# A change to a kernel

A Trainium2 kernel in Tile for eight cores. Each change is traced through the code before it is run; then its result is given, and at the end why.

## The inputs

From the reference program:

~~~python
D_MODEL = 1024
BATCH = 1
SEQ = 512
DEPTH = 2
D_FF = 2816
MLSTM_HEADS = 4
MLSTM_HEAD_DIM = 64
MLSTM_WIDTH = MLSTM_HEADS * MLSTM_HEAD_DIM
MLSTM_CHUNK = 64
SSM_HEADS = 8
SSM_HEAD_DIM = 64
SSM_WIDTH = SSM_HEADS * SSM_HEAD_DIM
SSM_STATE = 128
SSM_GROUPS = 2
SSM_CONV = 4
SSM_CONV_DIM = SSM_WIDTH + 2 * SSM_GROUPS * SSM_STATE
SSM_CHUNK = 128
DIFF_HEADS = 4
DIFF_QK_DIM = 32
DIFF_V_DIM = 64
DIFF_WIDTH = DIFF_HEADS * DIFF_V_DIM
Q_BLOCK = 128
REL_BUCKETS = 32
REL_MAX_DIST = 128
D_MIX = MLSTM_WIDTH + SSM_WIDTH + DIFF_WIDTH
IN_SPLIT_SIZES = (MLSTM_WIDTH, MLSTM_WIDTH, MLSTM_WIDTH, MLSTM_WIDTH, MLSTM_HEADS, MLSTM_HEADS,
                  SSM_WIDTH, SSM_CONV_DIM, SSM_HEADS,
                  2 * DIFF_HEADS * DIFF_QK_DIM, 2 * DIFF_HEADS * DIFF_QK_DIM, DIFF_WIDTH)
D_IN = sum(IN_SPLIT_SIZES)
NORM_EPS = 1e-6
kernel_name = 'hymba_style_mlstm_ssd_diffattn_macaron'
~~~

The reference program's inputs, by name, type and shape, before any split over the cores:

~~~text
x: bfloat16 [1, 512, 1024]
ffn1_norm_w: bfloat16 [2, 1024]
ffn1_w_gate: bfloat16 [2, 1024, 2816]
ffn1_w_up: bfloat16 [2, 1024, 2816]
ffn1_w_down: bfloat16 [2, 2816, 1024]
mix_norm_w: bfloat16 [2, 1024]
w_in: bfloat16 [2, 1024, 3344]
mlstm_gate_bias: bfloat16 [2, 2, 4]
mlstm_norm_w: bfloat16 [2, 256]
ssm_conv_w: bfloat16 [2, 4, 1024]
ssm_conv_b: bfloat16 [2, 1024]
ssm_dt_bias: bfloat16 [2, 8]
ssm_A_log: bfloat16 [2, 8]
ssm_D: bfloat16 [2, 8]
ssm_norm_w: bfloat16 [2, 512]
diff_q_norm_w: bfloat16 [2, 2, 32]
diff_k_norm_w: bfloat16 [2, 2, 32]
diff_lambda: bfloat16 [2, 4, 32]
diff_subln_w: bfloat16 [2, 64]
rel_bias: bfloat16 [32, 4]
w_out: bfloat16 [2, 1024, 1024]
ffn2_norm_w: bfloat16 [2, 1024]
ffn2_w_gate: bfloat16 [2, 1024, 2816]
ffn2_w_up: bfloat16 [2, 1024, 2816]
ffn2_w_down: bfloat16 [2, 2816, 1024]
~~~

## The kernel

This version passes the check below.

~~~python
import contextlib
import math
import ml_dtypes
import numpy as np
import concourse.bass as bass
from concourse import mybir
BF = mybir.dt.bfloat16
F32 = mybir.dt.float32
ACTF = mybir.ActivationFunctionType
OP = mybir.AluOpType
AX = mybir.AxisListType
ALL = ("core_a", "core_b", "hbm")
P = 128
NB = 4
NG = 2
nb = NB // NG
TT = nb * P
NK = 8
FF = 352
EPS = 1e-6
GROUPS = [list(range(8))]
def input_shard_spec():
    col3 = (None, None, ALL)
    return {
        "x": col3,
        "ffn1_w_gate": col3, "ffn1_w_up": col3, "ffn1_w_down": (None, ALL, None),
        "ffn2_w_gate": col3, "ffn2_w_up": col3, "ffn2_w_down": (None, ALL, None),
        "w_out": col3,
        "ffn1_norm_w": (None, ALL), "ffn2_norm_w": (None, ALL), "mix_norm_w": (None, ALL),
    }
def _t5_bucket(n):
    n = np.maximum(n, 0)
    nf = np.maximum(n, 1).astype(np.float32)
    large = 16 + (np.log(nf / np.float32(16)) / np.float32(math.log(128 / 16)) * np.float32(16)).astype(np.int32)
    large = np.minimum(large, 31)
    return np.where(n < 16, n, large)
def _consts():
    i = np.arange(P)
    ident = np.eye(P, dtype=np.float32)
    triu = (i[:, None] <= i[None, :]).astype(np.float32)
    lows = (i[:, None] > i[None, :]).astype(np.float32)
    ones = np.ones((P, P), np.float32)
    e127 = np.zeros((P, P), np.float32)
    e127[127, :] = 1
    cf = np.concatenate([ident, triu, lows, ones, e127], axis=1)
    neg = np.float32(-1e30)
    mask_st = np.where(i[:, None] > i[None, :], neg, 0).astype(np.float32)
    mask_ts = np.where(i[None, :] > i[:, None], neg, 0).astype(np.float32)
    flip = ident[::-1].copy()
    cb = np.concatenate([ident, flip, mask_st, mask_ts, ones], axis=1).astype(ml_dtypes.bfloat16)
    rel = 511 - np.arange(640)
    bk = _t5_bucket(rel)
    oh = np.zeros((64, 640), np.float32)
    for j, (r, b) in enumerate(zip(rel, bk)):
        if r >= 0:
            oh[b, j] = 1
        else:
            oh[32, j] = neg
    oh = oh.astype(ml_dtypes.bfloat16)
    sel = np.zeros((8, 10), np.float32)
    for c in range(8):
        sel[c, 0 if c < 4 else 1] = 1
        sel[c, 2 + 4 * (c // 4): 6 + 4 * (c // 4)] = 1
    return cf, cb, oh, sel
def kernel(tc, ins, outs):
    nc = tc.nc
    out = outs[0]
    cf_np, cb_np, oh_np, sel_np = _consts()
    cf_d = nc.inline_tensor(cf_np, name="constf")
    cb_d = nc.inline_tensor(cb_np, name="constb")
    oh_d = nc.inline_tensor(oh_np, name="conoh")
    sel_d = nc.inline_tensor(sel_np, name="consel")
    strip_d = nc.dram_tensor("strip_scratch", [1, 640], BF)
    V, S, T, G = nc.vector, nc.scalar, nc.tensor, nc.gpsimd
    SYNC = mybir.DependencyInfo(mybir.DependencyClass.Sync, mybir.DependencyReason.DATA)
    with contextlib.ExitStack() as es:
        wp = es.enter_context(tc.sbuf_pool(name="wp", bufs=1))
        cp = es.enter_context(tc.sbuf_pool(name="cp", bufs=1))
        wk = es.enter_context(tc.sbuf_pool(name="wk", bufs=2))
        pm = es.enter_context(tc.psum_pool(name="pm", bufs=8))
        def big(shape, name):
            return pm.tile(shape, F32, name=name, tag="big")
        def small(shape, dt, name):
            return pm.tile(shape, dt, name=name, tag="big")
        def work(shape, dt, name, bufs=2):
            return wk.tile(shape, dt, name=name, tag=name, bufs=bufs)
        c = nc.sync.partition_id()
        h = c % 4
        g2 = c // 4
        dma = nc.sync.dma_start
        cb = cp.tile([P, 5 * P], BF, name="cb")
        x0 = cp.tile([P, NB, P], BF, name="x0")
        nw_b = cp.tile([P, 3, 2], BF, name="nw_b")
        nwf = cp.tile([P, 6], F32, name="nwf")
        cf = cp.tile([P, 5 * P], F32, name="cf")
        identb = cb[:, 0:P]
        flipb = cb[:, P:2 * P]
        mask_st = cb[:, 2 * P:3 * P]
        mask_ts = cb[:, 3 * P:4 * P]
        onesb = cb[:, 4 * P:5 * P]
        identf = cf[:, 0:P]
        triu = cf[:, P:2 * P]
        lows = cf[:, 2 * P:3 * P]
        onesf = cf[:, 3 * P:4 * P]
        e127 = cf[:, 4 * P:5 * P]
        selt = cp.tile([P, 10], F32, name="selt")
        cwc = cp.tile([P, 3, 8], BF, name="cwc")
        cbr = cp.tile([1, 3, 2, P], BF, name="cbr")
        gbi = cp.tile([P, 2, 2], BF, name="gbi")
        dtb = cp.tile([P, 2], BF, name="dtb")
        alg = cp.tile([P, 2], BF, name="alg")
        dsk = cp.tile([P, 2], BF, name="dsk")
        lamt = cp.tile([P, 2, 4, 32], BF, name="lamt")
        qkw = cp.tile([64, 2, 2], BF, name="qkw")
        wyb = cp.tile([P, 2, 2], BF, name="wyb")
        rbt = cp.tile([64, 1], BF, name="rbt")
        oht = cp.tile([64, 640], BF, name="oht")
        W = {}
        def items_ffn(nm, l):
            wgu = wp.tile([P, NK, 2 * FF], BF, name=f"wgu_{nm}_{l}", tag="wgu", bufs=3)
            wd = wp.tile([P, 3, 1024], BF, name=f"wd_{nm}_{l}", tag="wd", bufs=3)
            W[nm, l] = (wgu, wd)
            wg = ins[nm + "_w_gate"][l].rearrange("(k p) n -> p k n", p=P)
            wu = ins[nm + "_w_up"][l].rearrange("(k p) n -> p k n", p=P)
            hk = NK // 2
            it = []
            for q in range(2):
                ks = slice(q * hk, (q + 1) * hk)
                it.append((wgu[:, ks, 0:FF], wg[:, ks, :]))
                it.append((wgu[:, ks, FF:2 * FF], wu[:, ks, :]))
            dn = ins[nm + "_w_down"][l]
            it.append((wd[:, 0:2, :], dn[0:256, :].rearrange("(j p) n -> p j n", p=P)))
            it.append((wd[0:96, 2, :], dn[256:352, :]))
            return it
        def items_mix(l):
            wa = wp.tile([P, NK, 512], BF, name=f"wa_{l}", tag="wa", bufs=1)
            wx = wp.tile([P, NK, 320], BF, name=f"wx_{l}", tag="wx", bufs=1)
            wgt = wp.tile([P, NK, 4], BF, name=f"wgt_{l}")
            wo = wp.tile([P, 8, P], BF, name=f"wo_{l}")
            W["m", l] = (wa, wx, wgt, wo)
            wi = ins["w_in"][l].rearrange("(k p) n -> p k n", p=P)
            it = []
            it.append((wx[:, :, 0:128], wi[:, :, bass.ds(2056 + g2 * 128, 128)]))
            it.append((wx[:, :, 128:256], wi[:, :, bass.ds(2312 + g2 * 128, 128)]))
            it.append((wx[:, :, 256:320], wi[:, :, bass.ds(1544 + c * 64, 64)]))
            for j, o in enumerate([1024 + h, 2568 + c, 1028 + h]):
                it.append((wgt[:, :, j:j + 1], wi[:, :, bass.ds(o, 1)]))
            offs = [2576 + h * 64, 2832 + h * 64, h * 64, 256 + h * 64, 512 + h * 64, 3088 + h * 64,
                    768 + h * 64, 1032 + c * 64]
            for j, o in enumerate(offs):
                it.append((wa[:, :, j * 64:(j + 1) * 64], wi[:, :, bass.ds(o, 64)]))
            wod = ins["w_out"][l]
            it.append((wo[0:64, 0:4, :], wod[0:256].rearrange("(r q) n -> q r n", q=64)))
            it.append((wo[0:64, 4:8, :], wod[768:1024].rearrange("(r q) n -> q r n", q=64)))
            it.append((wo[64:128, :, :], wod[256:768].rearrange("(r q) n -> q r n", q=64)))
            return it
        def items_small():
            it = [(selt[:], sel_d[bass.ds(c, 1), :].partition_broadcast(P))]
            cw = ins["ssm_conv_w"].rearrange("l k f -> f (l k)")
            cbv = ins["ssm_conv_b"]
            for i, (o, n) in enumerate([(512 + g2 * 128, 128), (768 + g2 * 128, 128), (c * 64, 64)]):
                it.append((cwc[0:n, i, :], cw[bass.ds(o, n), :]))
                it.append((cbr[:, i, :, 0:n], cbv[:, bass.ds(o, n)].unsqueeze(0)))
            gb = ins["mlstm_gate_bias"].rearrange("l a f -> (l a) f")
            it.append((gbi[:].rearrange("p l a -> p (l a)").unsqueeze(2), gb[:, bass.ds(h, 1)].partition_broadcast(P)))
            for t, nm in [(dtb, "ssm_dt_bias"), (alg, "ssm_A_log"), (dsk, "ssm_D")]:
                it.append((t[:].unsqueeze(2), ins[nm][:, bass.ds(c, 1)].partition_broadcast(P)))
            it.append((lamt[:].rearrange("p l a d -> p (l a d)"),
                       ins["diff_lambda"].rearrange("l a d -> (l a d)").unsqueeze(0).partition_broadcast(P)))
            it.append((qkw[:, 0, :], ins["diff_q_norm_w"].rearrange("l a b -> (a b) l")))
            it.append((qkw[:, 1, :], ins["diff_k_norm_w"].rearrange("l a b -> (a b) l")))
            it.append((wyb[0:64, 0, :], ins["mlstm_norm_w"][:, bass.ds(h * 64, 64)].rearrange("l f -> f l")))
            it.append((wyb[0:64, 1, :], ins["diff_subln_w"].rearrange("l f -> f l")))
            it.append((wyb[64:128, 0, :], ins["ssm_norm_w"][:, bass.ds(c * 64, 64)].rearrange("l f -> f l")))
            it.append((rbt[0:32, :], ins["rel_bias"][:, bass.ds(h, 1)]))
            it.append((oht[:], oh_d[:, :]))
            return it
        paced = []
        def issue(item, after=None):
            with nc.allow_non_contiguous_dma("parameter columns"):
                i = dma(out=item[0], in_=item[1])
            if after is not None:
                tc.add_manual_dep(i.ins, after.ins.name, SYNC, reason="pace the weight loads")
        def event(inst):
            if paced:
                for item in paced.pop(0)():
                    issue(item, inst)
        nwi = [(nw_b[:, j, :], ins[nm].rearrange("l f -> f l"))
               for j, nm in enumerate(["ffn1_norm_w", "mix_norm_w", "ffn2_norm_w"])]
        for it in [(x0[:], ins["x"][0].rearrange("(b p) f -> p b f", p=P)), (cb[:], cb_d[:, :])] + nwi:
            issue(it)
        first = items_ffn("ffn1", 0)
        for it in first[0:4]:
            issue(it)
        G.memset(cwc[64:128, 2, :], 0.0)
        G.memset(rbt[32:64, :], 1.0)
        mh = cp.tile([P, 8], F32, name="mh")
        G.memset(mh[:], -0.5)
        V.tensor_copy(nwf[:], nw_b[:].rearrange("p a l -> p (a l)"))
        resid = cp.tile([P, NB, P], F32, name="resid")
        dg = [cp.tile([P, 8, P], BF, name=f"dg{b}") for b in range(NB)]
        xgf = [cp.tile([P, 8, TT // 2 + nb], F32, name=f"xg{g}") for g in range(NG)]
        xg = [t[:].bitcast(BF) for t in xgf]
        yg = [cp.tile([P, 8, TT], BF, name=f"yg{g}") for g in range(NG)]
        sg = [cp.tile([P, 8, nb], F32, name=f"sg{g}") for g in range(NG)]
        xbc = cp.tile([P, 3, 3 + 512], BF, name="xbc")
        kdT = cp.tile([64, 512], BF, name="kdT")
        tmv = cp.tile([P, NB, 4, 65], BF, name="tmv")
        G.memset(xbc[:, :, 0:3], 0.0)
        for b in range(NB):
            G.memset(tmv[:, b, 2, 64:65], 1.0)
        nsem = 60
        shared = [t[:] for t in dg + xgf + yg + sg]
        cc = es.enter_context(tc.collective(replica_groups=GROUPS, shared_outs=shared, sems=nsem))
        semi = [0]
        def exchange(dst, src, **pat):
            sem = cc.sems[semi[0]]
            semi[0] += 1
            inc = cc.remote_dma_broadcast_einops(dst, src, remote_sem=sem, **pat)
            cc.wait_inc(sem, inc, acquire=[dst])
        def gather(dst, src):
            exchange(dst, src, repeat="R p f -> S p R f")
        prep = {}
        def prepare_shared():
            lp = small([1, 512], F32, "lp")
            line = cp.tile([1, 640], BF, name="line")
            T.matmul(lp[:], lhsT=rbt[:], rhs=oht[:, 0:512], start=True, stop=True)
            S.copy(line[:, 0:512], lp[:])
            lp2 = small([1, 128], F32, "lp2")
            T.matmul(lp2[:], lhsT=rbt[:], rhs=oht[:, 512:640], start=True, stop=True)
            S.copy(line[:, 512:640], lp2[:])
            dma(out=strip_d[:, :], in_=line[:])
            strip = cp.tile([P, 512], BF, name="strip")
            src = strip_d[0:1, 0:512]
            dma(out=strip[:], in_=bass.AP(src.tensor, src.offset, [[1, P], [1, 512]]))
            prep["strip"] = strip
            cw5 = cp.tile([P, 3, 8], BF, name="cw5")
            V.tensor_scalar(cw5[:], cwc[:], 0.5, None, OP.mult)
            V.tensor_scalar(cbr[:, 0:2], cbr[:, 0:2], 0.5, None, OP.mult)
            V.tensor_scalar(cbr[:, 2, :, 0:64], cbr[:, 2, :, 0:64], 0.5, None, OP.mult)
            lamp = cp.tile([P, 2, 2, 32], F32, name="lamp")
            for l in range(2):
                lam4 = lamt[:, l].rearrange("p (a b) d -> p a b d", a=2)
                V.tensor_tensor(lamp[:, l], lam4[:, :, 0, :], lam4[:, :, 1, :], OP.mult)
            ls = cp.tile([P, 2, 2], F32, name="ls")
            V.tensor_reduce(ls[:], lamp[:], AX.X, OP.add)
            S.activation(ls[:], ls[:], ACTF.Exp)
            nlam = cp.tile([P, 2], F32, name="nlam")
            an = cp.tile([P, 2, nb, 2], F32, name="an")
            G.memset(an[:], -1.0)
            sgn = cp.tile([P, nb, 2], F32, name="sgn")
            G.memset(sgn[:], -1.0)
            G.memset(sgn[:, :, 0:1], 1.0)
            ea = cp.tile([P, 2], F32, name="eal")
            S.activation(ea[:], alg[:], ACTF.Exp)
            bias3 = cp.tile([P, 2, nb, 3], F32, name="bias3")
            dskf = cp.tile([P, 2], F32, name="dskf")
            V.tensor_copy(dskf[:], dsk[:])
            qkf = cp.tile([64, 2, 2], F32, name="qkf")
            V.tensor_scalar(qkf[:, 0, :], qkw[:, 0, :], 32 ** -0.5, None, OP.mult)
            V.tensor_copy(qkf[:, 1, :], qkw[:, 1, :])
            wy = cp.tile([P, 2, 2], F32, name="wy")
            V.tensor_copy(wy[64:128, 0, :], wyb[64:128, 0, :])
            for l in range(2):
                lam_init = 0.8 - 0.6 * math.exp(-0.3 * l)
                V.scalar_tensor_tensor(nlam[:, l:l + 1], ls[:, l, 1:2], -lam_init, ls[:, l, 0:1], OP.add, OP.subtract)
                for j in range(nb):
                    V.tensor_scalar(an[:, l, j, 0:1], ea[:, l:l + 1], -1.0, None, OP.mult)
                    V.tensor_copy(bias3[:, l, j, 0:1], gbi[:, l, 0:1])
                    V.tensor_copy(bias3[:, l, j, 1:2], dtb[:, l:l + 1])
                    V.tensor_copy(bias3[:, l, j, 2:3], gbi[:, l, 1:2])
                V.tensor_tensor(wy[0:64, 0, l:l + 1], wyb[0:64, 0, l:l + 1], selt[0:64, 0:1], OP.mult)
                V.scalar_tensor_tensor(wy[0:64, 1, l:l + 1], wyb[0:64, 1, l:l + 1], 1.0 - lam_init, selt[0:64, 1:2], OP.mult, OP.mult)
                diag = cp.tile([P, 3, 4, P], BF, name=f"diag{l}", tag="diag", bufs=2)
                for i in range(3):
                    V.tensor_tensor(diag[:, i], identb.unsqueeze(1).to_broadcast([P, 4, P]),
                                    cw5[:, i, 4 * l:4 * l + 4].unsqueeze(2).to_broadcast([P, 4, P]), OP.mult)
                prep[l] = dict(an=an[:, l], bias3=bias3[:, l], dsk=dskf[:, l:l + 1], nlam=nlam[:, l:l + 1],
                               wq=qkf[:, 0, l:l + 1], wk=qkf[:, 1, l:l + 1], diag=diag,
                               wyo=wy[0:64, 0, l:l + 1], wyd=wy[0:64, 1, l:l + 1], wys=wy[64:128, 0, l:l + 1])
            prep["sgn"] = sgn
        def rpow(dst, src, scale, n, name):
            t = wk.tile([P, n], F32, name=name + "_ms", tag=f"rp_ms{n}", bufs=4)
            V.tensor_scalar(t[:], src, scale, EPS, OP.mult, OP.add)
            G.tensor_tensor(dst, t[:], mh[:, 0:n], OP.pow)
        def rs(g):
            return resid[:, g * nb:(g + 1) * nb, :].rearrange("p b t -> p (b t)")
        def send_x(g, wcol):
            pxf = work([P, TT // 2 + nb], F32, "px", 3)
            px = pxf[:].bitcast(BF)
            sq = work([P, TT], BF, "sqx")
            S.activation(sq[:], rs(g), ACTF.Square)
            V.tensor_scalar(px[:, 0:TT], rs(g), wcol, None, OP.mult)
            sp = small([P, nb], F32, "ssx")
            for j in range(nb):
                T.matmul(sp[:, j:j + 1], lhsT=sq[:, j * P:(j + 1) * P], rhs=onesb[:, 0:1], start=True, stop=True)
            i = V.tensor_copy(pxf[:, TT // 2:TT // 2 + nb], sp[:])
            gather(xgf[g][:], pxf[:])
            event(i)
        def get_r(g):
            ss = work([P, nb], F32, "ssr", 4)
            V.tensor_reduce(ss[:], xgf[g][:, :, TT // 2:TT // 2 + nb].rearrange("p r j -> p j r"), AX.X, OP.add)
            r = work([P, nb], F32, "r", 4)
            rpow(r[:], ss[:], 1.0 / 1024, nb, "r")
            hr = work([P, nb], F32, "hr", 4)
            V.tensor_scalar(hr[:], r[:], 0.5, None, OP.mult)
            return r, hr
        def ffn_a(g, nm, l):
            wgu, wd = W[nm, l]
            r, hr = get_r(g)
            h2 = work([P, nb], F32, "h2", 4)
            V.tensor_tensor(h2[:], hr[:], r[:], OP.mult)
            for j in range(nb):
                b = g * nb + j
                xs = [xg[g][:, k, j * P:(j + 1) * P] for k in range(NK)]
                gp = big([P, FF], "gp")
                up = big([P, FF], "up")
                for k in range(NK):
                    T.matmul(gp[:], lhsT=xs[k], rhs=wgu[:, k, 0:FF], start=k == 0, stop=k == NK - 1)
                    T.matmul(up[:], lhsT=xs[k], rhs=wgu[:, k, FF:2 * FF], start=k == 0, stop=k == NK - 1)
                th = work([P, FF], F32, "th")
                S.activation(th[:], gp[:], ACTF.Tanh, scale=hr[:, j:j + 1])
                t = work([P, FF], F32, "tg")
                V.scalar_tensor_tensor(t[:], th[:], 1.0, gp[:], OP.add, OP.mult)
                hh = work([P, FF], BF, "hh")
                V.scalar_tensor_tensor(hh[:], up[:], h2[:, j:j + 1], t[:], OP.mult, OP.mult)
                tp = small([P, 3, P], BF, "htp")
                ht = work([P, 3, P], BF, "ht")
                for q in range(3):
                    w = min(P, FF - q * P)
                    T.transpose(tp[0:w, q, :], hh[:, q * P:q * P + w], identb)
                V.tensor_copy(ht[:, 0:2, :], tp[:, 0:2, :])
                S.copy(ht[0:96, 2, :], tp[0:96, 2, :])
                ds = work([P, 8, P], BF, "dsend", 3)
                for n in range(2):
                    dn = big([P, 512], "dn")
                    for q in range(3):
                        w = min(P, FF - q * P)
                        T.matmul(dn[:], lhsT=ht[0:w, q, :], rhs=wd[0:w, q, n * 512:(n + 1) * 512], start=q == 0, stop=q == 2)
                    o = ds[:, 4 * n:4 * n + 4, :].rearrange("p a f -> p (a f)")
                    i = S.copy(o, dn[:]) if n == 0 else V.tensor_copy(o, dn[:])
                exchange(dg[b][:], ds[:], rearrange="R p S f -> S p R f")
                event(i)
        def ffn_b(g):
            acc = small([P, TT], F32, "acc")
            for j in range(nb):
                b = g * nb + j
                for r in range(8):
                    T.matmul(acc[:, j * P:(j + 1) * P], lhsT=dg[b][:, r, :], rhs=identb, start=r == 0, stop=r == 7)
            V.scalar_tensor_tensor(rs(g), acc[:], 0.5, rs(g), OP.mult, OP.add)
        mst = {}
        def bc(ap2, n):
            return ap2.unsqueeze(2).to_broadcast([ap2.shape[0], ap2.shape[1], n])
        def mixer_a(l, g):
            wa, wx, wgt, wo = W["m", l]
            pr = prep[l]
            t0 = g * TT
            B = range(nb)
            if g == 0:
                m0 = work([P, 1], F32, "m0")
                V.memset(m0[:], 0.0)
                mst.update(ssm=None, ssmb=None, C=None, Cb=None, m=m0[:])
            x = xg[g]
            r, hr = get_r(g)
            dr = work([P, nb, P], F32, "dr")
            V.tensor_tensor(dr[:], identf.unsqueeze(1).to_broadcast([P, nb, P]), bc(r[:], P), OP.mult)
            gt = small([P, nb, 4], F32, "gt")
            for j in B:
                for k in range(NK):
                    T.matmul(gt[:, j, 0:3], lhsT=x[:, k, j * P:(j + 1) * P], rhs=wgt[:, k, 0:3], start=k == 0, stop=k == NK - 1)
            xpa = big([P, 2, TT], "xpa")
            for i in range(2):
                for k in range(NK):
                    T.matmul(xpa[:, i, :], lhsT=wx[:, k, i * P:(i + 1) * P], rhs=x[:, k, 0:TT], start=k == 0, stop=k == NK - 1)
            xpx = big([64, TT], "xpx")
            for k in range(NK):
                T.matmul(xpx[:], lhsT=wx[:, k, 256:320], rhs=x[:, k, 0:TT], start=k == 0, stop=k == NK - 1)
            rbp = small([P, TT], F32, "rbp")
            T.matmul(rbp[:], lhsT=onesf, rhs=dr[:].rearrange("p j t -> p (j t)"), start=True, stop=True)
            rb = work([P, TT], F32, "rb")
            S.copy(rb[:], rbp[:])
            cw = slice(3 + t0, 3 + t0 + TT)
            V.tensor_tensor(xbc[:, 0:2, cw], xpa[:], rb[:].unsqueeze(1).to_broadcast([P, 2, TT]), OP.mult)
            V.tensor_tensor(xbc[0:64, 2, cw], xpx[:], rb[0:64, :], OP.mult)
            aps = []
            for j in B:
                ap_ = big([P, 512], "ap")
                for k in range(NK):
                    T.matmul(ap_[:], lhsT=x[:, k, j * P:(j + 1) * P], rhs=wa[:, k, :], start=k == 0, stop=k == NK - 1)
                aps.append(ap_)
            pre = work([P, nb, 3], F32, "pre")
            V.tensor_tensor(pre[:], gt[:, :, 0:3], bc(r[:], 3), OP.mult)
            V.tensor_tensor(pre[:], pre[:], pr["bias3"], OP.add)
            ip = pre[:, :, 0]
            vv = work([P, nb, 2], F32, "vv")
            V.tensor_tensor(vv[:], pre[:, :, 1:3], prep["sgn"][:], OP.mult)
            av = work([P, nb, 2], F32, "av")
            V.scalar_tensor_tensor(av[:], vv[:], -1.0, vv[:], OP.mult, OP.min)
            ee = work([P, nb, 2], F32, "ee")
            S.activation(ee[:], av[:], ACTF.Exp)
            y0 = work([P, nb, 2], F32, "y0")
            V.tensor_scalar(y0[:], ee[:], -0.30685, 1.0, OP.mult, OP.add)
            V.tensor_tensor(y0[:], y0[:], ee[:], OP.mult)
            e2 = work([P, nb, 2], F32, "e2")
            S.activation(e2[:], y0[:], ACTF.Exp)
            nu = work([P, nb, 2], F32, "nu")
            V.scalar_tensor_tensor(nu[:], ee[:], 1.0, e2[:], OP.add, OP.subtract)
            de = work([P, nb, 2], F32, "de")
            V.scalar_tensor_tensor(de[:], ee[:], 1.0, e2[:], OP.add, OP.add)
            V.reciprocal(de[:], de[:])
            V.tensor_tensor(nu[:], nu[:], de[:], OP.mult)
            V.scalar_tensor_tensor(y0[:], nu[:], 2.0, y0[:], OP.mult, OP.add)
            sp = work([P, nb, 2], F32, "sp")
            V.scalar_tensor_tensor(sp[:], vv[:], 0.0, y0[:], OP.max, OP.add)
            lf = work([P, nb, 2], F32, "lfg")
            V.tensor_tensor(lf[:], sp[:], pr["an"], OP.mult)
            lff = lf[:].rearrange("p j a -> p (j a)")
            lm = work([P, nb * 2, P], F32, "lm")
            V.tensor_tensor(lm[:], lows.unsqueeze(1).to_broadcast([P, nb * 2, P]), bc(lff, P), OP.mult)
            lm4 = lm[:].rearrange("p (j a) t -> p j a t", a=2)
            di = work([P, nb, P], F32, "di")
            V.tensor_tensor(di[:], identf.unsqueeze(1).to_broadcast([P, nb, P]), bc(ip, P), OP.mult)
            cps = small([P, 3, nb, 2], F32, "cps")
            for i, m in enumerate([triu, onesf, lows]):
                T.matmul(cps[:, i].rearrange("p j a -> p (j a)"), lhsT=m, rhs=lff, start=True, stop=True)
            dps = small([P, 2, nb, P], F32, "dps")
            for j in B:
                T.matmul(dps[:, 0, j, :], lhsT=lm4[:, j, 0, :], rhs=triu, start=True, stop=False)
                T.matmul(dps[:, 0, j, :], lhsT=identb, rhs=mask_st, start=False, stop=True)
            T.matmul(dps[:, 1], lhsT=triu, rhs=lm4[:, :, 1, :], start=True, stop=False)
            T.matmul(dps[:, 1], lhsT=onesf, rhs=di[:], start=False, stop=False)
            T.matmul(dps[:, 1], lhsT=identb, rhs=mask_ts.unsqueeze(1).to_broadcast([P, nb, P]), start=False, stop=True)
            cs = work([P, 3, nb, 2], F32, "cs")
            V.tensor_copy(cs[:], cps[:])
            ds = work([P, nb, P], F32, "ds")
            S.activation(ds[:], dps[:, 0], ACTF.Exp)
            es_ = work([P, 2, nb], F32, "es")
            S.activation(es_[:], cs[:, 0:2, :, 0], ACTF.Exp)
            mx = work([P, nb], F32, "mx")
            V.tensor_reduce(mx[:], dps[:, 1], AX.X, OP.max)
            mxl = small([P, nb], F32, "mxl")
            T.matmul(mxl[:], lhsT=e127, rhs=mx[:], start=True, stop=True)
            mm = work([P, nb + 1], F32, "mm", 3)
            V.tensor_copy(mm[:, 0:1], mst["m"])
            for j in B:
                V.scalar_tensor_tensor(mm[:, j + 1:j + 2], cs[:, 1, j, 1:2], mm[:, j:j + 1], mxl[:, j:j + 1], OP.add, OP.max)
            mst["m"] = mm[:, nb:nb + 1]
            ar = work([P, 4, nb], F32, "ar")
            tb_ = work([P, nb], F32, "tb_")
            V.tensor_tensor(tb_[:], cs[:, 0, :, 1], mm[:, 0:nb], OP.add)
            mt = work([P, nb], F32, "mt")
            V.tensor_tensor(mt[:], tb_[:], mx[:], OP.max)
            V.tensor_scalar(ar[:, 1, :], mt[:], -1.0, None, OP.mult)
            V.tensor_tensor(ar[:, 0, :], tb_[:], mt[:], OP.subtract)
            t4 = work([P, 2, nb], F32, "t4")
            V.scalar_tensor_tensor(t4[:, 0, :], cs[:, 2, :, 1], -math.log(8.0), ip, OP.add, OP.add)
            V.tensor_tensor(t4[:, 1, :], cs[:, 1, :, 1], mm[:, 0:nb], OP.add)
            V.tensor_tensor(ar[:, 2:4, :], t4[:], mm[:, 1:nb + 1].unsqueeze(1).to_broadcast([P, 2, nb]), OP.subtract)
            ea = work([P, 4, nb], F32, "ea")
            S.activation(ea[:], ar[:], ACTF.Exp)
            dm = work([P, nb, P], F32, "dm")
            for j in B:
                S.activation(dm[:, j, :], dps[:, 1, j, :], ACTF.Exp, bias=ar[:, 1, j:j + 1])
            sq = work([P, nb, 128], F32, "sqd")
            to = work([P, nb, 128], F32, "to")
            hz = work([P, nb, 64], F32, "hz")
            for j in B:
                S.activation(sq[:, j, :], aps[j][:, 0:128], ACTF.Square, scale=r[:, j:j + 1])
            s4 = work([P, nb * 4], F32, "s4")
            V.tensor_reduce(s4[:], sq[:].rearrange("p j (a d) -> p (j a) d", d=32), AX.X, OP.add)
            r4 = work([P, nb * 4], F32, "r4")
            rpow(r4[:], s4[:], 1.0 / 32, nb * 4, "r4")
            for j in B:
                b = g * nb + j
                S.activation(tmv[:, b, :, 0:64], aps[j][:, 128:384].rearrange("p (a d) -> p a d", a=4), ACTF.Copy, scale=r[:, j:j + 1])
                S.activation(to[:, j, :], aps[j][:, 384:512], ACTF.Tanh, scale=hr[:, j:j + 1])
                V.tensor_scalar(hz[:, j, :], aps[j][:, 448:512], hr[:, j:j + 1], None, OP.mult)
            r4r = work([P, nb, 4], F32, "r4r")
            V.tensor_tensor(r4r[:], r4[:].rearrange("p (j a) -> p j a", a=4), bc(r[:], 4), OP.mult)
            qb = work([P, nb, 128], BF, "qb")
            for j in B:
                V.tensor_tensor(qb[:, j, :].rearrange("p (a d) -> p a d", a=4), aps[j][:, 0:128].rearrange("p (a d) -> p a d", a=4),
                                bc(r4r[:, j, :], 32), OP.mult)
            so = work([P, nb, 64], F32, "so")
            G.tensor_scalar(so[:], to[:, :, 0:64], 0.5, 0.5, OP.mult, OP.add)
            sz = work([P, nb, 64], F32, "sz")
            V.scalar_tensor_tensor(sz[:], to[:, :, 64:128], 1.0, hz[:], OP.add, OP.mult)
            tq = small([64, 4, TT], BF, "tq")
            for j in B:
                b = g * nb + j
                tj = slice(j * P, (j + 1) * P)
                T.transpose(tq[:, 0, tj], tmv[:, b, 0, 0:64], identb)
                T.transpose(tq[:, 1, tj], tmv[:, b, 1, 0:64], identb)
                T.transpose(tq[:, 2, tj], qb[:, j, 0:64], identb)
                T.transpose(tq[:, 3, tj], qb[:, j, 64:128], identb)
            qt = work([64, 2, TT], BF, "qt")
            V.tensor_copy(qt[:], tq[:, 0:2, :])
            dqT = work([64, TT], BF, "dqT")
            S.activation(dqT[:], tq[:, 2, :], ACTF.Copy, scale=pr["wq"])
            S.activation(kdT[:, t0:t0 + TT], tq[:, 3, :], ACTF.Copy, scale=pr["wk"])
            ac = work([P, 3, TT], BF, "ac")
            cva = big([P, 2, TT], "cva")
            cvx = big([64, TT], "cvx")
            for i in range(3):
                n = P if i < 2 else 64
                dst = cva[:, i, :] if i < 2 else cvx[:]
                for k in range(4):
                    T.matmul(dst, lhsT=pr["diag"][0:n, i, k, 0:n], rhs=xbc[0:n, i, t0 + k:t0 + k + TT], start=k == 0, stop=False)
                T.matmul(dst, lhsT=cbr[:, i, l, 0:n], rhs=onesb[0:1, 0:1].to_broadcast([1, TT]), start=False, stop=True)
            tca = work([P, 2, TT], F32, "tca")
            S.activation(tca[:], cva[:], ACTF.Tanh)
            tcx = work([64, TT], F32, "tcx")
            S.activation(tcx[:], cvx[:], ACTF.Tanh)
            V.scalar_tensor_tensor(ac[:, 0:2, :], tca[:], 1.0, cva[:], OP.add, OP.mult)
            V.scalar_tensor_tensor(ac[0:64, 2, :], tcx[:], 1.0, cvx[:], OP.add, OP.mult)
            sT = small([P, nb, P], F32, "sT")
            for j in B:
                tj = slice(j * P, (j + 1) * P)
                T.matmul(sT[:, j, :], lhsT=ac[:, 0, tj], rhs=ac[:, 1, tj], start=True, stop=True)
            pT = work([P, nb, P], BF, "pT")
            V.tensor_tensor(pT[:], sT[:], ds[:], OP.mult)
            tb = small([P, nb, 192], BF, "tb")
            for j in B:
                tj = slice(j * P, (j + 1) * P)
                T.transpose(tb[:, j, 0:128], ac[:, 0, tj], identb)
                T.transpose(tb[:, j, 128:192], ac[0:64, 2, tj], identb[0:64, 0:64])
            bt = work([P, nb, 192], BF, "bt")
            V.tensor_copy(bt[:], tb[:])
            xd = work([P, nb, 64], BF, "xd")
            V.tensor_tensor(xd[:], bt[:, :, 128:192], bc(sp[:, :, 0], 64), OP.mult)
            xw = work([P, nb, 64], BF, "xw")
            V.tensor_tensor(xw[:], xd[:], ds[:, :, 127:128].to_broadcast([P, nb, 64]), OP.mult)
            yp = small([P, 2, nb, 64], F32, "yp")
            stp = small([P, nb, 64], F32, "stp")
            for j in B:
                if g * nb + j < NB - 1:
                    T.matmul(stp[:, j, :], lhsT=bt[:, j, 0:128], rhs=xw[:, j, :], start=True, stop=True)
                T.matmul(yp[:, 0, j, :], lhsT=pT[:, j, :], rhs=xd[:, j, :], start=True, stop=True)
            y1 = work([P, nb, 64], F32, "y1")
            V.scalar_tensor_tensor(y1[:], bt[:, :, 128:192], pr["dsk"], yp[:, 0], OP.mult, OP.add)
            for j in B:
                b = g * nb + j
                if b > 0:
                    T.matmul(yp[:, 1, j, :], lhsT=ac[:, 1, j * P:(j + 1) * P], rhs=mst["ssmb"], start=True, stop=True)
                    V.scalar_tensor_tensor(y1[:, j, :], yp[:, 1, j, :], es_[:, 0, j:j + 1], y1[:, j, :], OP.mult, OP.add)
                if b < NB - 1:
                    ns = work([P, 64], F32, "ns")
                    nsb = work([P, 64], BF, "nsb")
                    if b > 0:
                        V.scalar_tensor_tensor(ns[:], mst["ssm"], es_[:, 1, j:j + 1], stp[:, j, :], OP.mult, OP.add)
                    else:
                        V.tensor_copy(ns[:], stp[:, j, :])
                    V.tensor_copy(nsb[:], ns[:])
                    mst["ssm"], mst["ssmb"] = ns[:], nsb[:]
            y2 = work([P, nb, 64], F32, "y2")
            V.tensor_tensor(y2[:], y1[:], sz[:], OP.mult)
            ysq = work([P, nb, 64], F32, "ysq")
            yss = work([P, nb], F32, "yss", 3)
            for j in B:
                i = S.activation(ysq[:, j, :], y2[:, j, :], ACTF.Square, accum_out=yss[:, j:j + 1])
            gather(sg[g][:], yss[:])
            event(i)
            yt = work([P, nb, 128], BF, "yt")
            sm = small([P, nb, P], F32, "sm")
            pmt = work([P, nb, P], BF, "pmt")
            dsum = work([P, nb], F32, "dsum")
            tpm = small([P, nb, P], BF, "tpm")
            for j in B:
                tj = slice(j * P, (j + 1) * P)
                T.matmul(sm[:, j, :], lhsT=qt[:, 0, tj], rhs=qt[:, 1, tj], start=True, stop=True)
                V.scalar_tensor_tensor(pmt[:, j, :], sm[:, j, :], 0.125, dm[:, j, :], OP.mult, OP.mult, accum_out=dsum[:, j:j + 1])
                T.transpose(tpm[:, j, :], pmt[:, j, :], identb)
            pmT = work([P, nb, P], BF, "pmT")
            S.copy(pmT[:], tpm[:])
            kw = work([P, nb, 64], BF, "kw")
            V.tensor_tensor(kw[:], tmv[:, g * nb:(g + 1) * nb, 1, 0:64], bc(ea[:, 2, :], 64), OP.mult)
            hn = small([P, nb, 64], F32, "hn")
            cst = small([64, nb, 68], F32, "cst")
            for j in B:
                b = g * nb + j
                T.matmul(hn[:, j, :], lhsT=pmT[:, j, :], rhs=tmv[:, b, 2, 0:64], start=True, stop=True)
                if b < NB - 1:
                    T.matmul(cst[:, j, 0:65], lhsT=kw[:, j, :], rhs=tmv[:, b, 2, :], start=True, stop=True)
            hi = small([P, nb, 68], F32, "hi")
            it = work([P, nb, 65], F32, "it")
            for j in B:
                b = g * nb + j
                if b > 0:
                    T.matmul(hi[:, j, 0:65], lhsT=qt[:, 0, j * P:(j + 1) * P], rhs=mst["Cb"], start=True, stop=True)
                    S.activation(it[:, j, :], hi[:, j, 0:65], ACTF.Copy, scale=ea[:, 0, j:j + 1])
                else:
                    G.memset(it[:, j, :], 0.0)
                if b < NB - 1:
                    ncs = work([64, 65], F32, "ncs")
                    ncb = work([64, 65], BF, "ncb")
                    if b > 0:
                        V.scalar_tensor_tensor(ncs[:], mst["C"], ea[0:64, 3, j:j + 1], cst[:, j, 0:65], OP.mult, OP.add)
                    else:
                        V.tensor_copy(ncs[:], cst[:, j, 0:65])
                    V.tensor_copy(ncb[:], ncs[:])
                    mst["C"], mst["Cb"] = ncs[:], ncb[:]
            num = work([P, nb, 64], F32, "num")
            V.tensor_tensor(num[:], it[:, :, 0:64], hn[:], OP.add)
            den = work([P, nb], F32, "den")
            V.tensor_tensor(den[:], it[:, :, 64], dsum[:], OP.add)
            V.scalar_tensor_tensor(den[:], den[:], -1.0, den[:], OP.mult, OP.max)
            V.tensor_tensor(den[:], den[:], ea[:, 1, :], OP.max)
            V.reciprocal(den[:], den[:])
            hm = work([P, nb, 64], F32, "hm")
            V.tensor_tensor(hm[:], num[:], bc(den[:], 64), OP.mult)
            hsq = work([P, nb, 64], F32, "hsq")
            hss = work([P, nb], F32, "hss")
            for j in B:
                S.activation(hsq[:, j, :], hm[:, j, :], ACTF.Square, accum_out=hss[:, j:j + 1])
            rh = work([P, nb], F32, "rh")
            rpow(rh[:], hss[:], 1.0 / 64, nb, "rh")
            for j in B:
                V.scalar_tensor_tensor(yt[:, j, 0:64], hm[:, j, :], rh[:, j:j + 1], so[:, j, :], OP.mult, OP.mult)
            ll = work([P, nb, 2], F32, "ll")
            pps = []
            for j in B:
                b = g * nb + j
                n = (b + 1) * P
                tj = slice(j * P, (j + 1) * P)
                pp = []
                for i in range(2):
                    sc = big([P, 512], "sc")
                    T.matmul(sc[:, 0:n], lhsT=dqT[32 * i:32 * i + 32, tj], rhs=kdT[32 * i:32 * i + 32, 0:n], start=True, stop=False)
                    T.matmul(sc[:, 0:n], lhsT=flipb, rhs=prep["strip"][:, 512 - n:512], start=False, stop=True)
                    nm = work([P, 1], F32, "nm", 4)
                    V.tensor_reduce(nm[:], sc[:, 0:n], AX.X, OP.max, negate=True)
                    pi = work([P, 512], BF, "pi", 4)
                    S.activation(pi[:, 0:n], sc[:, 0:n], ACTF.Exp, bias=nm[:], accum_out=ll[:, j, i:i + 1])
                    pp.append(pi)
                pps.append(pp)
            od = small([P, nb, 64], F32, "od")
            osq = work([P, nb, 64], F32, "osq")
            oss = work([P, nb], F32, "oss")
            for j in B:
                b = g * nb + j
                n = (b + 1) * P
                V.reciprocal(ll[:, j, :], ll[:, j, :])
                V.tensor_tensor(ll[:, j, 1:2], ll[:, j, 1:2], pr["nlam"], OP.mult)
                p2 = work([P, 512], BF, "p2s")
                V.tensor_scalar(p2[:, 0:n], pps[j][1][:, 0:n], ll[:, j, 1:2], None, OP.mult)
                aa = work([P, 512], BF, "aa")
                V.scalar_tensor_tensor(aa[:, 0:n], pps[j][0][:, 0:n], ll[:, j, 0:1], p2[:, 0:n], OP.mult, OP.add)
                ta = small([P, 4, P], BF, "ta")
                for q in range(b + 1):
                    T.transpose(ta[:, q, :], aa[:, q * P:(q + 1) * P], identb)
                at = work([P, 4, P], BF, "at")
                S.copy(at[:, 0:b + 1, :], ta[:, 0:b + 1, :])
                for q in range(b + 1):
                    T.matmul(od[:, j, :], lhsT=at[:, q, :], rhs=tmv[:, q, 3, 0:64], start=q == 0, stop=q == b)
                S.activation(osq[:, j, :], od[:, j, :], ACTF.Square, accum_out=oss[:, j:j + 1])
            ro = work([P, nb], F32, "ro")
            rpow(ro[:], oss[:], 1.0 / 64, nb, "ro")
            yd = work([P, nb, 64], BF, "yd")
            V.tensor_tensor(yd[:], od[:], bc(ro[:], 64), OP.mult)
            gsq = work([P, nb, 8], F32, "gsq")
            gss = work([P, nb], F32, "gss")
            V.tensor_tensor(gsq[:], sg[g][:].rearrange("p r j -> p j r"), selt[:, 2:10].unsqueeze(1).to_broadcast([P, nb, 8]), OP.mult)
            V.tensor_reduce(gss[:], gsq[:], AX.X, OP.add)
            rg = work([P, nb], F32, "rg")
            rpow(rg[:], gss[:], 1.0 / 256, nb, "rg")
            V.tensor_tensor(yt[:, :, 64:128], y2[:], bc(rg[:], 64), OP.mult)
            t1 = small([P, 2, TT], BF, "t1")
            for j in B:
                tj = slice(j * P, (j + 1) * P)
                T.transpose(t1[:, 0, tj], yt[:, j, :], identb)
                T.transpose(t1[0:64, 1, tj], yd[:, j, :], identb)
            yo = work([P, TT], BF, "yo", 3)
            S.activation(yo[64:128, :], t1[64:128, 0, :], ACTF.Copy, scale=pr["wys"])
            ym = work([64, TT], F32, "ym")
            S.activation(ym[:], t1[0:64, 0, :], ACTF.Copy, scale=pr["wyo"])
            i = V.scalar_tensor_tensor(yo[0:64, :], t1[0:64, 1, :], pr["wyd"], ym[:], OP.mult, OP.add)
            gather(yg[g][:], yo[:])
            event(i)
        def mixer_b(l, g):
            wo = W["m", l][3]
            acc = small([P, TT], F32, "acc")
            for r in range(8):
                T.matmul(acc[:], lhsT=wo[:, r, :], rhs=yg[g][:, r, :], start=r == 0, stop=r == 7)
            V.tensor_tensor(rs(g), acc[:], rs(g), OP.add)
        store = {}
        def take(key, a, b_):
            def f():
                if key not in store:
                    store[key] = items_mix(key[1]) if key[0] == "m" else items_ffn(*key)
                return store[key][a:b_]
            return f
        store["ffn1", 0] = first
        store["s", 0] = items_small()
        def chain(*fs):
            return lambda: [x for f in fs for x in f()]
        paced.append(chain(lambda: first[4:6] + [(cf[:], cf_d[:, :])], take(("m", 0), 0, 2)))
        paced.append(chain(take(("m", 0), 2, 3), take(("s", 0), 0, 8), take(("m", 0), 3, 6)))
        paced.append(chain(take(("s", 0), 8, 30), take(("m", 0), 6, 9)))
        paced.append(take(("m", 0), 9, 12))
        paced.append(take(("m", 0), 12, 17))
        def spread(key, n, per):
            for q in range(0, n, per):
                paced.append(take(key, q, q + per))
        def pad(n):
            while len(paced) < n:
                paced.append(lambda: [])
        spread(("ffn2", 0), 6, 1)
        spread(("ffn1", 1), 6, 1)
        spread(("m", 1), 17, 3)
        spread(("ffn2", 1), 6, 1)
        def finish(g):
            fb = work([P, TT], BF, "fb")
            S.copy(fb[:], rs(g))
            ft = small([P, nb, P], BF, "ft")
            for j in range(nb):
                T.transpose(ft[:, j, :], fb[:, j * P:(j + 1) * P], identb)
            fo = work([P, nb, P], BF, "fo")
            V.tensor_copy(fo[:], ft[:])
            gather(yg[g][:], fo[:].rearrange("p j f -> p (j f)"))
            yv = yg[g][:].rearrange("p r (j f) -> p r j f", j=nb)
            for j in range(nb):
                b = g * nb + j
                dma(out=out[0, b * P:(b + 1) * P, :].rearrange("p (r f) -> p r f", r=8), in_=yv[:, :, j, :])
        def f1(l, g):
            ffn_a(g, "ffn1", l)
            ffn_b(g)
            send_x(g, nwf[:, 2 + l:3 + l])
        def f2(l, g):
            ffn_a(g, "ffn2", l)
            ffn_b(g)
            if l == 0:
                send_x(g, nwf[:, 1:2])
            else:
                finish(g)
        def mb(l, g):
            mixer_b(l, g)
            send_x(g, nwf[:, 4 + l:5 + l])
        for g in range(NG):
            tx = small([P, nb, P], BF, "tx")
            for j in range(nb):
                T.transpose(tx[:, j, :], x0[:, g * nb + j, :], identb)
            V.tensor_copy(rs(g), tx[:].rearrange("p j t -> p (j t)"))
            send_x(g, nwf[:, 0:1])
        f1(0, 0)
        prepare_shared()
        mixer_a(0, 0)
        f1(0, 1)
        mb(0, 0)
        mixer_a(0, 1)
        f2(0, 0)
        mb(0, 1)
        f1(1, 0)
        f2(0, 1)
        mixer_a(1, 0)
        f1(1, 1)
        mb(1, 0)
        mixer_a(1, 1)
        f2(1, 0)
        mb(1, 1)
        f2(1, 1)
~~~

## The check

Each version is built for the chip and then run in the instruction-level simulator with its race detector on. The run must end, and the outputs must be finite and agree with the reference within bounds. A version can fail by a data race, a semaphore race, a deadlock, NaN or inf, wrong values, a read of memory that it has not written, or a refusal by the build. The simulator fills memory that was never written with NaN and refuses most reads of bytes that still belong to an earlier tile. Tile gives a tile its slot at its first write; tiles of one tag take their slots in the order in which the code first writes them, while other ready work may be reordered; a deadlock over slots is found when the kernel is built. The race detector takes semaphore waits and drains, with what follows from them, as order. Queue order serves between TensorE's matmuls and transposes, except in the row-tile case below; on another engine it does not order a compute instruction's write after an earlier compute instruction's read, whatever the distance. It also counts as data races, when nothing orders them, two engines on one PSUM bank and 32-partition quadrant, reads included; two matmuls from different row tiles of one tiling mode into one bank and quadrant; and two Pool instructions in which different Q7 cores both read or both write the same 16 partitions, the cores being counted from each operand's start partition. A wait on an engine's compute instruction covers its earlier compute instructions. Most reads of SBUF or PSUM bytes last written under another tensor's name are refused, padding included.

## Change 1, to the kernel above

~~~diff
--- before.py
+++ after.py
@@ -341,6 +341,7 @@
                     i = S.copy(o, dn[:]) if n == 0 else V.tensor_copy(o, dn[:])
                 exchange(dg[b][:], ds[:], rearrange="R p S f -> S p R f")
                 event(i)
+                yield
         def ffn_b(g):
             acc = small([P, TT], F32, "acc")
             for j in range(nb):
@@ -388,6 +389,7 @@
                 for k in range(NK):
                     T.matmul(ap_[:], lhsT=x[:, k, j * P:(j + 1) * P], rhs=wa[:, k, :], start=k == 0, stop=k == NK - 1)
                 aps.append(ap_)
+            yield
             pre = work([P, nb, 3], F32, "pre")
             V.tensor_tensor(pre[:], gt[:, :, 0:3], bc(r[:], 3), OP.mult)
             V.tensor_tensor(pre[:], pre[:], pr["bias3"], OP.add)
@@ -461,6 +463,7 @@
             dm = work([P, nb, P], F32, "dm")
             for j in B:
                 S.activation(dm[:, j, :], dps[:, 1, j, :], ACTF.Exp, bias=ar[:, 1, j:j + 1])
+            yield
             sq = work([P, nb, 128], F32, "sqd")
             to = work([P, nb, 128], F32, "to")
             hz = work([P, nb, 64], F32, "hz")
@@ -498,6 +501,7 @@
             dqT = work([64, TT], BF, "dqT")
             S.activation(dqT[:], tq[:, 2, :], ACTF.Copy, scale=pr["wq"])
             S.activation(kdT[:, t0:t0 + TT], tq[:, 3, :], ACTF.Copy, scale=pr["wk"])
+            yield
             ac = work([P, 3, TT], BF, "ac")
             cva = big([P, 2, TT], "cva")
             cvx = big([64, TT], "cvx")
@@ -513,6 +517,7 @@
             S.activation(tcx[:], cvx[:], ACTF.Tanh)
             V.scalar_tensor_tensor(ac[:, 0:2, :], tca[:], 1.0, cva[:], OP.add, OP.mult)
             V.scalar_tensor_tensor(ac[0:64, 2, :], tcx[:], 1.0, cvx[:], OP.add, OP.mult)
+            yield
             sT = small([P, nb, P], F32, "sT")
             for j in B:
                 tj = slice(j * P, (j + 1) * P)
@@ -560,6 +565,7 @@
                 i = S.activation(ysq[:, j, :], y2[:, j, :], ACTF.Square, accum_out=yss[:, j:j + 1])
             gather(sg[g][:], yss[:])
             event(i)
+            yield
             yt = work([P, nb, 128], BF, "yt")
             sm = small([P, nb, P], F32, "sm")
             pmt = work([P, nb, P], BF, "pmt")
@@ -616,6 +622,7 @@
             rpow(rh[:], hss[:], 1.0 / 64, nb, "rh")
             for j in B:
                 V.scalar_tensor_tensor(yt[:, j, 0:64], hm[:, j, :], rh[:, j:j + 1], so[:, j, :], OP.mult, OP.mult)
+            yield
             ll = work([P, nb, 2], F32, "ll")
             pps = []
             for j in B:
@@ -633,6 +640,7 @@
                     S.activation(pi[:, 0:n], sc[:, 0:n], ACTF.Exp, bias=nm[:], accum_out=ll[:, j, i:i + 1])
                     pp.append(pi)
                 pps.append(pp)
+            yield
             od = small([P, nb, 64], F32, "od")
             osq = work([P, nb, 64], F32, "osq")
             oss = work([P, nb], F32, "oss")
@@ -657,6 +665,7 @@
             rpow(ro[:], oss[:], 1.0 / 64, nb, "ro")
             yd = work([P, nb, 64], BF, "yd")
             V.tensor_tensor(yd[:], od[:], bc(ro[:], 64), OP.mult)
+            yield
             gsq = work([P, nb, 8], F32, "gsq")
             gss = work([P, nb], F32, "gss")
             V.tensor_tensor(gsq[:], sg[g][:].rearrange("p r j -> p j r"), selt[:, 2:10].unsqueeze(1).to_broadcast([P, nb, 8]), OP.mult)
@@ -722,39 +731,39 @@
                 b = g * nb + j
                 dma(out=out[0, b * P:(b + 1) * P, :].rearrange("p (r f) -> p r f", r=8), in_=yv[:, :, j, :])
         def f1(l, g):
-            ffn_a(g, "ffn1", l)
+            yield from ffn_a(g, "ffn1", l)
             ffn_b(g)
             send_x(g, nwf[:, 2 + l:3 + l])
         def f2(l, g):
-            ffn_a(g, "ffn2", l)
+            yield from ffn_a(g, "ffn2", l)
             ffn_b(g)
             if l == 0:
                 send_x(g, nwf[:, 1:2])
             else:
                 finish(g)
-        def mb(l, g):
+        def mix(l, g):
+            if l == 0 and g == 0:
+                prepare_shared()
+            yield from mixer_a(l, g)
+            yield
             mixer_b(l, g)
             send_x(g, nwf[:, 4 + l:5 + l])
+        def chain_gen(*gens):
+            for q in gens:
+                yield from q
+                yield
+        def weave(a, b, pattern):
+            for ch in pattern:
+                next(a if ch == "A" else b, None)
         for g in range(NG):
             tx = small([P, nb, P], BF, "tx")
             for j in range(nb):
                 T.transpose(tx[:, j, :], x0[:, g * nb + j, :], identb)
             V.tensor_copy(rs(g), tx[:].rearrange("p j t -> p (j t)"))
             send_x(g, nwf[:, 0:1])
-        f1(0, 0)
-        prepare_shared()
-        mixer_a(0, 0)
-        f1(0, 1)
-        mb(0, 0)
-        mixer_a(0, 1)
-        f2(0, 0)
-        mb(0, 1)
-        f1(1, 0)
-        f2(0, 1)
-        mixer_a(1, 0)
-        f1(1, 1)
-        mb(1, 0)
-        mixer_a(1, 1)
-        f2(1, 0)
-        mb(1, 1)
-        f2(1, 1)
+        t0 = chain_gen(f1(0, 0), mix(0, 0), f2(0, 0), f1(1, 0), mix(1, 0), f2(1, 0))
+        t1 = chain_gen(f1(0, 1), mix(0, 1), f2(0, 1), f1(1, 1), mix(1, 1), f2(1, 1))
+        weave(t0, t1, "AAA" "AAABAABAABAA" "BBBABBABBABB" "AAABAABBAABAABAA" "BBBABBABBABB" "BBBBBB")
+        for t in (t0, t1):
+            for _ in t:
+                pass
~~~

### Trace

1. Hunks in order.
- `ffn_a` gains a `yield` after each j's `event(i)`.
- `mixer_a` gains eight yields: after `aps`, `dm`, `kdT`, `ac`, the `sg` gather, the mLSTM half of `yt`, `pps` and `yd`. Tiles left live at them: `aps` and `gt` (PSUM tag "big", 8 slots), plus work tiles such as `r`, `hr`, `y2`, `yt`, `pi`.
- `f1` and `f2` become generators, and `mb` becomes `mix`, which runs `prepare_shared()` for l=0, g=0, then `mixer_a`, a yield, `mixer_b` and `send_x`.
- `chain_gen` adds a yield after each phase. `weave` takes one step per letter.
- The straight call list becomes two chains plus a pattern. Tile shapes and the `paced` list are unchanged. The order of `event` calls relative to weight readers changes.

2. Steps per phase. `f1` and `f2` take 3 steps: j=0, j=1, then `ffn_b` with the send. `mix` takes 10: eight ending at yields inside `mixer_a` (s1 to s8), s9 ending after the `yg` gather, and s10 with `mixer_b` and `send_x`. Each chain has 3+10+3+3+10+3 = 32 steps.

3. The pattern by hand.
- "AAA": f1(0,0).
- "AAABAABAABAA": mix(0,0) s1-s3, f1(0,1) j0, s4-s5, f1(0,1) j1, s6-s7, f1(0,1) send, s8-s9.
- "BBBABBABBABB": mix(0,1) s1-s3, mix(0,0) s10, mix(0,1) s4-s5, f2(0,0) j0, s6-s7, f2(0,0) j1, s8-s9.
- "AAABAABBAABAABAA": f2(0,0) send, f1(1,0) j0, f1(1,0) j1, mix(0,1) s10, f1(1,0) send, mix(1,0) s1, f2(0,1) j0 and j1, mix(1,0) s2-s3, f2(0,1) send, s4-s5, f1(1,1) j0, s6-s7.
- "BBBABBABBABB": f1(1,1) j1 and send, mix(1,1) s1, then mix(1,0) s8 to s10 among mix(1,1) s2 to s7.
- "BBBBBB": the rest of chain 1. The final drain runs f2(1,0).

4. Python state: does a mixer step meet another's `mst`? mix(0,1) starts after mix(0,0) s9. mix(1,0) s1 resets `mst` after mix(0,1) s10. mix(1,1) s2, s5 and s6 follow mix(1,0) s2, s5 and s6, which set `m`, `ssm` and `C`. This closes. `kdT` is also consistent: mix(1,1) s3 writes columns 256 to 511, while mix(1,0) s7 read only `kdT[...,0:n]` with n at most 256.

5. PSUM slots: can a wait cycle form? The widest case is mix(1,0) s1 followed by f2(0,1). Two `ap_` tiles and `gt` stay live, leaving 5 of 8 slots. One j of `ffn_a` uses `gp`, `up`, `tp` and two `dn`, each freed by its own consumers, none of which awaits mix(1,0) s2. In mix(1,1) s1 next to mix(1,0) s8, three held tiles stand beside `od` and `ta`. No cycle appears.

6. Work slots: `pi` has `bufs=4`, all four live from s7 to s8. mix(1,1) s7 is written after mix(1,0) s8, so its `pi` tiles follow the last readers. `r`, `hr` and `h2` have 4 buffers, and at most two owners interleave. This closes.

7. Weight loads: `event` pops one `paced` entry per call. The first five entries carry `first[4:6]`, `cf`, the small items and all 17 items of ("m",0). Then ("ffn2",0) fills entries 6 to 11, ("ffn1",1) entries 12 to 17, ("m",1) entries 18 to 23 at up to three items each, and ("ffn2",1) entries 24 to 29.

8. Are early readers served? The two initial sends and f1(0,0) give events 1 to 5, so mix(0,0) and `prepare_shared` find all their items issued. Then:
- f1(0,1) j0: 6
- mix(0,0) s5: 7
- f1(0,1) j1: 8
- f1(0,1) send: 9
- mix(0,0) s9: 10
- mix(0,0) s10: 11

All six ("ffn2",0) items are out before f2(0,0) j0. This closes exactly.

9. Next: mix(0,1) s5 is event 12, f2(0,0) j0 is 13, f2(0,0) j1 is 14, mix(0,1) s9 is 15 and f2(0,0) send is 16. f1(1,0) j0 comes now. Is ("ffn1",1) fully loaded? Events 12 to 16 issued items 0 to 4: four pieces of `wgu` and `wd[:, 0:2, :]`. Item 5 is `it.append((wd[0:96, 2, :], dn[256:352, :]))`, entry 17.

10. The reader in f1(1,0) j0 is `rhs=wd[0:w, q, n * 512:(n + 1) * 512]`. At q=2, w = min(128, 352-256) = 96, so it reads `wd[0:96, 2, :]`. The next event is that same j's `event(i)`, after these matmuls, and `issue(item, inst)` even makes the load depend on `i`, the copy of `dn`. The write therefore comes after the read in code order, and nothing can move it ahead. In the old list `mb(0, 1)` stood before `f1(1, 0)` and supplied event 17. Now that step, mix(0,1) s10, runs after f1(1,0) j1. The old order was tight by one event, and the new one is short by one.

11. What do those bytes hold? Tag `wd` has `bufs=3`, and this is the third tile: `wd_ffn1_0`, `wd_ffn2_0`, `wd_ffn1_1`. A fresh slot was never written in plane q=2. A reused first slot would hold `wd_ffn1_0`. Either is a read of bytes this tile has not written. `W["ffn1", 1]` exists since event 12, so there is no Python KeyError, and item 4 has already given the tile a slot.

12. Is there a second shortfall? Event 17 is f1(1,0) j0, event 18 is j1, 19 is mix(0,1) s10 and 20 is f1(1,0) send. Then mix(1,0) s1 runs with ("m",1) entries 18 to 20 only, items 0 to 8. Items 6 to 8 cover `wa` blocks j=0 to 2, columns 0 to 191. The matmul reads `rhs=wa[:, k, :]`, all 512 columns, and columns 192 to 511 are not yet loaded. `wa` has `bufs=1`, so they are bytes of layer 0's `wa`. The old list placed `f2(0, 1)` before `mixer_a(1, 0)`, giving events 21 to 23. This is a second fault of the same kind.

13. Exchanges: their number is unchanged, so `cc.sems` is still indexed within `nsem = 60`. `cc.wait_inc` internals are not printed. No separate fault is shown there.

14. Weighing: the slot and state suspicions closed. The load pacing did not. The first fault met is f1(1,0) j0 reading `wd[0:96, 2, :]` before its load is issued, certain on every schedule. mix(1,0) s1 reading `wa` columns 192 to 511 comes later. NaN or wrong values would be only consequences, so the forecast is a failure by a read of memory unwritten or still another tile's.

Verdict before the run: it reads memory that it has not written, or goes out of bounds (chance of passing: 3 in 100).

### Result

The version read memory that it had not written, or went out of bounds.

~~~text
concourse.bass_interp.WorkerFailure: Worker process crashed during simulation: 1 (exit code 1), 2 (exit code 1), 3 (exit code 1), 4 (exit code 1), 5 (exit code 1), 6 (exit code 1), 7 (exit code 1), 8 (exit code 1)
Worker 1 raised RuntimeError: Attempt to read data for sbuf tensor wd_ffn1_1_1226 (id: 256) accessed memory that's uninitialized
(The other workers' errors are in this exception's `raised`, and on stderr.)
~~~

## Trying a fix

Steps 9, 10 and 12 found it: `wd_ffn1_1_1226`, uninitialized on all eight workers, is the `wd` tile whose item 5 sits in entry 17, while f1(1,0) j0 follows event 16. Layer 1's `wa` is short too, so both loads need earlier entries.

~~~diff
--- before.py
+++ after.py
@@ -715,5 +715,5 @@
                 paced.append(lambda: [])
         spread(("ffn2", 0), 6, 1)
-        spread(("ffn1", 1), 6, 1)
+        spread(("ffn1", 1), 6, 2)
         spread(("m", 1), 17, 3)
         spread(("ffn2", 1), 6, 1)
~~~

Two items per entry put ("ffn1",1) in entries 12 to 14, before event 16. ("m",1) moves to 15 to 20, complete when mix(1,0) s1 follows event 20; layer 0's `wa` and `wx` were last read before event 11. ("ffn2",1) takes 21 to 26, ahead of f2(1,1) j0 after event 32. Tile sizes and slots stay the same. What remains is a fault of the new interleaving, such as a race around an exchange, that the crash hid. Chance of passing: 88 in 100.

The patched version passed the check.

With both loads moved, the check found no further fault; the patched version was not run on a chip. The patch cures the fault: item 5 goes out in entry 14, two before event 16, and `wa`'s last item in entry 19, one before event 20. It gives up one-item pacing for ("ffn1", 1). "uninitialized on all eight workers" is more than is printed: all eight crashed, but only Worker 1's error is shown.

## Why change 1 failed

What decides is the check's rule that a matmul may read a tile's bytes only after they were written under that tile's name. After the direct loads at the start, the count of `event` calls alone decided when a weight load was issued. In the passing kernel `mb(0, 1)` stood before `f1(1, 0)` and protected the read, with no call to spare. The same rule covers `wa` at mix(1,0).

A chip would be harmed: the code puts the load after the read, so those matmuls would take stale SBUF bytes (not run).

The trace in hindsight. The forecast was right. Steps 9 and 10 decided it, and their counts hold. Step 8's "This closes exactly" is wrong: event 12, mix(0,1) s5, also comes before f2(0,0) j0, which needs only 11, so one call was to spare there. On step 11's alternative, the message says uninitialized, which fits a fresh slot; the slot itself is not printed. Step 12's second shortfall recounts too, but was never run alone: the first fault stopped the simulation, and the patched version moved both loads at once. Step 13 left the inside of `cc.wait_inc` open; that call only declares a coming count, for which this core's later uses of the acquired buffer wait, and the patched version passed without changing an exchange.

To carry over. When calls are reordered in a kernel whose loads are issued by a counter of calls, recount the calls before each tile's first reader and compare with the entry that carries its last load.
